# A change to a kernel

A Trainium2 kernel in raw Bass. Each change is traced through the code before it is run; then its result is given, and at the end why.

## The inputs

From the reference program:

~~~python
D_MODEL = 1024
BATCH = 1
SEQ = 1024
DEPTH = 1
D_MIX = D_MODEL
NSA_HEADS = 8
NSA_KV_HEADS = 2
NSA_HEAD_DIM = 64
NSA_WIDTH = NSA_HEADS * NSA_HEAD_DIM
NSA_KV_WIDTH = NSA_KV_HEADS * NSA_HEAD_DIM
CMP_LEN = 32
CMP_STRIDE = 16
CMP_HIDDEN = 2 * NSA_HEAD_DIM
SLC_BLOCK = 64
SLC_TOPN = 16
WINDOW = 512
Q_BLOCK = 128
HG_HEADS = 4
HG_KEY_DIM = 128
HG_VAL_DIM = 128
HG_WIDTH = HG_HEADS * HG_VAL_DIM
HG_CHUNK = 64
ROPE_THETA = 500000.0
ROT_DIM = NSA_HEAD_DIM // 4
D_FF = 4 * D_MODEL
EPS = 1e-6
NEG = -1e30
IN_SPLITS = (NSA_WIDTH, NSA_KV_WIDTH, NSA_KV_WIDTH, NSA_KV_WIDTH, NSA_KV_WIDTH,
             NSA_KV_WIDTH, NSA_KV_WIDTH, NSA_HEADS * 3,
             HG_HEADS * HG_KEY_DIM, HG_HEADS * HG_KEY_DIM, HG_WIDTH, HG_WIDTH)
D_IN = sum(IN_SPLITS)
kernel_name = 'hymba_nsa_hgrn2_block'
_drawn_inputs = setup_inputs
def setup_inputs(seed: int = 0) -> dict:
    key = jax.random.key(seed)
    ks = jax.random.split(key, 18)
    f32 = jnp.float32
    def w(k, shape, fan_in):
        return jax.random.normal(k, shape, f32) * fan_in ** -0.5
    def gain(k, shape):
        return 1.0 + 0.02 * jax.random.normal(k, shape, f32)
    L = DEPTH
    return {
        'x': jax.random.normal(ks[0], (BATCH, SEQ, D_MODEL), f32),
        'attn_norm': gain(ks[1], (L, D_MODEL)),
        'w_in': w(ks[2], (L, D_MODEL, D_IN), D_MODEL),
        'q_norm': gain(ks[3], (L, NSA_HEAD_DIM)),
        'k_norm': gain(ks[4], (L, NSA_HEAD_DIM)),
        'cmp_pe_k': 0.02 * jax.random.normal(ks[5], (L, CMP_LEN, NSA_HEAD_DIM), f32),
        'cmp_w1_k': w(ks[6], (L, CMP_LEN * NSA_HEAD_DIM, CMP_HIDDEN), CMP_LEN * NSA_HEAD_DIM),
        'cmp_w2_k': w(ks[7], (L, CMP_HIDDEN, NSA_HEAD_DIM), CMP_HIDDEN),
        'cmp_pe_v': 0.02 * jax.random.normal(ks[8], (L, CMP_LEN, NSA_HEAD_DIM), f32),
        'cmp_w1_v': w(ks[9], (L, CMP_LEN * NSA_HEAD_DIM, CMP_HIDDEN), CMP_LEN * NSA_HEAD_DIM),
        'cmp_w2_v': w(ks[10], (L, CMP_HIDDEN, NSA_HEAD_DIM), CMP_HIDDEN),
        'nsa_out_norm': gain(ks[11], (L, NSA_WIDTH)),
        'hgrn_lb': 0.5 * jax.random.normal(ks[12], (L + 1, HG_HEADS * HG_KEY_DIM), f32),
        'hgrn_out_norm': gain(ks[13], (L, HG_VAL_DIM)),
        'w_out': w(ks[14], (L, D_MIX, D_MODEL), D_MIX),
        'mlp_norm': gain(ks[15], (L, D_MODEL)),
        'w_mlp_in': w(ks[16], (L, D_MODEL, D_FF), D_MODEL),
        'w_mlp_out': w(ks[17], (L, D_FF, D_MODEL), D_FF),
    }
def setup_inputs(seed=0):
    import zlib
    import numpy as np
    out = dict(_drawn_inputs(seed))
    spreads = {}
    factors = {'attn_norm': 3.052,
     'q_norm': 7.249,
     'k_norm': 8.0,
     'cmp_pe_k': 47.903,
     'nsa_out_norm': 36.96,
     'hgrn_out_norm': 7.829,
     'mlp_norm': 11.148,
     'cmp_pe_v': 8.0}
    for name, (base, spread) in spreads.items():
        noise = np.random.default_rng([zlib.crc32(name.encode()), seed]).standard_normal(out[name].shape)
        drawn = base * np.exp(spread * noise) if base else spread * noise
        out[name] = __import__('jax').numpy.asarray(drawn.astype(out[name].dtype))
    for name, factor in factors.items():
        out[name] = (out[name] * factor).astype(out[name].dtype)
    return out
~~~

## The kernel

This version passes the check below. Parts that the changes do not touch are left out, as marked.

~~~python
import numpy as np
import concourse.bass as bass
from concourse import mybir
F32 = mybir.dt.float32
F32R = mybir.dt.float32r
BF16 = mybir.dt.bfloat16
I32 = mybir.dt.int32
ALU = mybir.AluOpType
ACT = mybir.ActivationFunctionType
AX = mybir.AxisListType.X
P = 128
S = 1024
D = 1024
NT = S // P
KC = D // P
NH, NG, DK = 8, 2, 64
# ... lines 17 to 24 left out
BW = 512
EPS = 1e-6
NEG = -1e30
Q0, KC0, VC0, KS0, VS0, KW0, VW0, GT0 = 0, 512, 640, 768, 896, 1024, 1152, 1280
NSAW = 1304
HQ0, HI0 = NSAW, NSAW + 1024
NHEADCOL = KW0 // DK + NG
# ... lines 32 to 37 stand in the diff
def constants():
    pos = np.arange(S, dtype=np.float32)
    inv = (np.float32(500000.0) ** (-np.arange(0, 16, 2, dtype=np.float32) / np.float32(16))).astype(np.float32)
    ang = (pos[:, None] * inv[None, :]).astype(np.float32)
    rope = np.concatenate([np.cos(ang), np.sin(ang)], axis=1).astype(np.float32)
    i = np.arange(P)
    eye = np.eye(P, dtype=np.float32)
# ... lines 45 to 60 left out
class Steps:
    def __init__(self, sem):
        self.sem, self.base, self.n = sem, 0, 0
    def mark(self, ins):
        self.n += 1
        return ins.then_inc(self.sem, 1)
    def now(self):
        return self.base + self.n
    def wait(self, eng):
        eng.wait_ge(self.sem, self.now())
    def enter(self, trip, per):
        self.start, self.per = self.base + self.n, per
        self.base, self.n = trip * per + self.start, 0
    def leave(self, trips):
        assert self.n == self.per, (self.n, self.per)
        self.base, self.n = self.start + trips * self.per, 0
class Items:
# ... lines 78 to 118 left out
        self.banks, self.before = [], []
# ... lines 120 to 129 left out
    def pair(self, j):
# ... lines 131 to 136 left out
        for half in range(2):
# ... lines 138 to 149 left out
def program(nc, x, attn_norm, w_in, q_norm, k_norm, cmp_pe_k, cmp_w1_k, cmp_w2_k, cmp_pe_v, cmp_w1_v,
# ... lines 151 to 154 left out
    def sb(name, shape, dt, offset=None):
        if offset is None:
            n = 2 if dt == BF16 else 4
            for k in shape[1:]:
                n *= k
            n = (n + 31) // 32 * 32
            offset = at["small"]
            at["small"] += n
        return nc.alloc_sbuf_tensor_at(name, list(shape), dt, offset=base + offset)
    HT_H = sb("hT_high", [P, KC, S], F32R, 0)
    HT_L = sb("hT_low", [P, KC, S], F32R, 32768)
    RING = 4
    w_raw = sb("w_raw", [P, RING, BW], F32, 65536)
    w_high = sb("w_high", [P, RING, BW], F32R, 73728)
    w_low = sb("w_low", [P, RING, BW], F32R, 81920)
    NSA_AT, FM_AT, HV_AT = 90112, 131840, 164608
    nsa = sb("nsa", [P, NT, NSAW], F32, NSA_AT)
# ... lines 172 to 179 stand in the diff
    hsum, hrs_a, hrs_t, hrstd = (sb(n, [P, NT, 20], F32, HV_AT + 11264 + 640 * i)
                                 for i, n in enumerate(("h_sums", "h_rsqrt_a", "h_rsqrt_t", "h_rstd")))
    w1 = sb("cmp_w1", [P, 2, CMP_STEPS, P], F32, HV_AT)
    pairs = sb("cmp_tokens", [P, 2, NG, S // 2 + CMP_STEPS], F32, HV_AT + 16384)
    KS_H = sb("k_high", [P, 2, NG, S], F32R, 0)
    KS_L = sb("k_low", [P, 2, NG, S], F32R, 16384)
    QT = sb("q_stack", [P, 2, S], F32R, 32768)
    probs = sb("probs", [P, P_SLOTS, S], F32, 65536)
# ... lines 188 to 211 left out
    rope = sb("rope", [P, NT, 16], F32)
    eye = sb("eye", [P, P], F32)
    qg = sb("q_gain", [P, DK], F32)
    kg = sb("k_gain", [P, DK], F32)
    gates = sb("gates", [P, NT, 24], F32)
    valid = sb("valid", [P, NT], F32)
    ssq, rs_a, rs_t, rstd = (sb(n, [P, 64], F32) for n in ("sums_of_squares", "rsqrt_a", "rsqrt_t", "rstd"))
    ssq2 = sb("sums_of_halves", [P, 2, NT], F32)
    eps = sb("eps", [P, 1], F32)
# ... lines 221 to 226 stand in the diff
    negmax = sb("negmax", [P, 34], F32, 63488)
    rsums = sb("row_sums", [P, 2, NT, 2], F32, 63648)
    coef = sb("coef", [P, 2, NT, 2], F32, 63776)
    cmx = sb("cmp_max", [P, 3, NT], F32, 63904)
# ... lines 231 to 233 left out
    kc = sb("cmp_k", [P, NG, NCP], F32)
    vc = sb("cmp_v", [P, 2, NG, DK], F32)
    assert base + at["small"] <= nc.sbuf_usable_end, (base, at["small"], nc.sbuf_usable_end)
    ps = nc.alloc_psum_tensor("ps", [P, 8, BW], F32)
    ps_bf = None
    def sem(name):
# ... lines 240 to 245 stand in the diff
    w_split = sem("w_split")
    w_used = sem("w_used")
    sums_ready = sem("sums_ready")
    logs_ready = sem("logs_ready")
    root_ready = sem("root_ready")
    norm_step = sem("norm_step")
    rows_ready = sem("rows_ready")
    rowsT_done = sem("rowsT_done")
    rows_high = sem("rows_high")
    rows_low = sem("rows_low")
    proj_full = sem("proj_full")
    proj_out = sem("proj_out")
# ... lines 258 to 313 left out
    sqd = sem("hidden_squared")
    h_high = sem("hidden_high_ready")
    h_low = sem("hidden_low_ready")
# ... lines 317 to 323 stand in the diff
    def load_chunk(eng, n, j, src, width=BW, first=False):
        if not first:
            eng.wait_ge(w_split, n + j - RING + 1)
        eng.dma_start(w_raw[:, j % RING, 0:width], src).then_inc(w_loaded[j % RING], 16)
    def split_chunk(eng, n, n4, j, width=BW, first=False):
        s = j % RING
        eng.wait_ge(w_loaded[s], (n4 + j // RING + 1) * 16)
        if not first:
            eng.wait_ge(w_used, n + j - RING + 1)
# ... lines 333 to 335 left out
        eng.tensor_tensor(w_low[:, s, 0:width], w_raw[:, s, 0:width],
                          w_high[:, s, 0:width].bitcast(F32), ALU.subtract).then_inc(w_split, 1)
    def three_passes(out_ap, a_hl, b_hl, first, last):
        ins = None
# ... lines 340 to 342 left out
    def chunk_signals(ins, b, k, full):
        if b == 7:
            ins.then_inc(w_used, 1)
        elif k == KC - 1:
            ins.then_inc(full, 1)
    def rows_chunk(pe, n, j, width, full, bank_free=None):
        s, k = j % RING, j % KC
        pe.wait_ge(w_split, n + j + 1)
        for t in range(NT):
            if k == 0 and bank_free is not None:
                bank_free(t)
            a = [h[:, k, t * P:(t + 1) * P] for h in (HT_H, HT_L)]
            b = [w[:, s, 0:width] for w in (w_high, w_low)]
            chunk_signals(three_passes(ps[:, t, 0:width], a, b, k == 0, k == KC - 1), t, k, full)
    def cols_chunk(pe, n, j, full, bank_free=None):
        s, k = j % RING, j % KC
        pe.wait_ge(w_split, n + j + 1)
        for b in range(8):
            c, half = divmod(b, 2)
            if k == 0 and bank_free is not None:
                bank_free(b)
# ... lines 364 to 396 stand in the diff
    head_bufs = [b[:, :, 0:NHEADCOL] for b in (hsum, hrs_a, hrs_t, hrstd)]
    def cols_of(a, b):
        return [x[:, a:b] for x in norm_bufs]
    def table_for(act, func):
        act.activation(unused[:], eps[:], func)
    def root_act(act, bufs, width):
        sums, _, log, root = bufs
        n = roots["act"] = roots["act"] + 1
        act.activation(log, sums, ACT.Ln, bias=eps[:, 0:1], scale=1.0 / width).then_inc(logs_ready, 1)
        act.wait_ge(logs_ready, n)
        act.activation(root, log, ACT.Exp, scale=-0.5).then_inc(root_ready, 1)
    def root_dve(dve, bufs, width):
        n = roots["dve"] = roots["dve"] + 1
        dve.wait_ge(root_ready, n)
        sums, a, t, r = bufs
        vnorm.mark(dve.tensor_scalar(a, sums, 1.0 / width, EPS, ALU.mult, ALU.add))
        vnorm.mark(dve.tensor_tensor(t, r, r, ALU.mult))
        vnorm.wait(dve)
        vnorm.mark(dve.tensor_tensor(t, t, a, ALU.mult))
        vnorm.wait(dve)
        vnorm.mark(dve.tensor_scalar(t, t, -0.5, 1.5, ALU.mult, ALU.add))
        vnorm.wait(dve)
        vnorm.mark(dve.tensor_tensor(r, r, t, ALU.mult))
        vnorm.wait(dve)
# ... lines 421 to 425 left out
    def pair_tokens(eng_copy, kv, b):
        for g in range(NG):
            for a in range(2):
                eng_copy(pairs[a * DK:(a + 1) * DK, kv, g, b * BW // 2:(b + 1) * BW // 2],
                         ps[g * DK:(g + 1) * DK, 1 + 2 * kv + b, a:BW:2]).then_inc(tok_pairs[b], 1)
# ... lines 431 to 467 left out
    w_in0 = w_in[0]
# ... lines 469 to 477 left out
    def fill_pe(N, bank0, source):
        for f in range(4):
            for q in range(4):
                ins = nc.tensor.transpose(ps[:, bank0 + f, q * P:(q + 1) * P], source(f, q), eye[:])
            ins.then_inc(rowsT_done, 1)
    def fill_act(act, N, bank0, high, gain):
        for f in range(4):
            act.wait_ge(rowsT_done, N + f + 1)
            act.activation(high(f), ps[:, bank0 + f, :], ACT.Copy, scale=gain(f)).then_inc(rows_high, 1)
    def fill_dve(dve, N, bank0, high, low, gain):
        for f in range(4):
            dve.wait_ge(rows_high, N + f + 1)
            dve.scalar_tensor_tensor(low(f), ps[:, bank0 + f, :], gain(f), high(f).bitcast(F32), ALU.mult, ALU.subtract)\
                .then_inc(rows_low, 1)
# ... lines 492 to 501 left out
    def mix_unit(u):
        part, blk, tg = u // 4, (u // 2) % 2, u % 2
        return part, blk, tg, 4 - 4 * (u % 2)
    Y_AT, O_AT, X_AT = 16, 24, 32
    with nc.Block() as block:
# ... lines 507 to 515 stand in the diff
                    for kv, w in enumerate((cmp_w1_k, cmp_w1_v)):
                        sp.dma_start(w1[:, kv, :, :], w[0].rearrange("(s p) h -> p s h", p=P)).then_inc(c2_loaded, 16)
                with sp.Fori(0, 2) as i:
                    n = (i + (1 + 2 * pair)) * KC
                    for j in range(KC):
                        load_chunk(sp, n, j, w_in0[j * P:(j + 1) * P, bass.ds(i * BW + col0, BW)])
            sp.wait_ge(w_used, 8 * len(blocks))
            sp.dma_start(masks[:], c_masks.bitcast(BF16)).then_inc(m_loaded, 16)
            sp.dma_start(cmask[:], c_cmask.bitcast(BF16)).then_inc(m_loaded, 16)
            sp.wait_ge(o_free, 72)
            sp.dma_start(tree[:, :, :].rearrange("p n t -> p (n t)"), c_tree).then_inc(t_loaded, 16)
            for m in range(16):
                if m == RING:
                    sp.wait_ge(q_up, 2)
                    sp.wait_ge(k_up, 2)
                    sp.wait_ge(f_up, 2)
                    for t in range(NT):
                        sp.dma_start(x1[:, t, :], x[0, t * P:(t + 1) * P, :]).then_inc(x2_loaded, 16)
                part, blk, k = m // 8, (m // 4) % 2, m % 4
                load_chunk(sp, W_OUT_AT, m, w_out[0, (4 * part + k) * P:(4 * part + k + 1) * P, blk * BW:(blk + 1) * BW])
            def load_hidden(i):
                n = hidden_chunk(i)
                for j in range(RING):
                    sp.wait_ge(w_split, n + (j - RING + 1))
# ... lines 540 to 542 left out
            def load_mlp_out(i, last=False):
                n = mlp_out_chunk(i) - (RING if last else 0)
                for j in range(RING):
                    half, fc = divmod(j, 2)
                    sp.wait_ge(w_split, n + (j - RING + 1))
# ... lines 548 to 554 left out
            for t in range(NT):
                sp.wait_ge(res_out, added(NFB) - NT + t + 1)
                sp.dma_start(out[0, t * P:(t + 1) * P, :], x1[:, t, :]).then_inc(out_sent, 16)
            sp.wait_ge(out_sent, 16 * NT)
        @block.gpsimd
        def _(pool):
# ... lines 561 to 569 left out
            def stage_head(n, slot, src):
                pool.tensor_copy(stage[:, slot, :, :, :], src.unsqueeze(2).to_broadcast([P, NT, 2, DK])).then_inc(stage_ready, 1)
# ... lines 572 to 587 left out
            def split_to(high, low, n, n4, j, used):
                pool.wait_ge(w_loaded[j], (n4 + 1) * 16)
                if used is not None:
                    pool.wait_ge(w_used, used + (j + 1))
                stand_alone(pool)
                pool.tensor_copy(high[:, j, :], w_raw[:, j, :]).then_inc(w_highs, 1)
# ... lines 594 to 596 left out
            for m in range(16):
                if m == 4:
                    pool.wait_ge(O_full, NT)
                    pool.wait_ge(rowsT_done, Y_AT + 8)
# ... lines 601 to 607 left out
            for j in range(RING):
                split_to(w2_high, w2_low, mlp_out_chunk(0), M4 + 2, j, MLP_AT - 4)
            with pool.Fori(1, NFB - 1) as i:
                for j in range(RING):
                    split_to(w_high, w_low, hidden_chunk(i + 1), i * 2 + (M4 + 1), j, hidden_chunk(i))
                for j in range(RING):
                    split_to(w2_high, w2_low, mlp_out_chunk(i), i * 2 + (M4 + 2), j, mlp_out_chunk(i - 1))
            for j in range(RING):
# ... lines 616 to 624 stand in the diff
                             (w2[:, 0, 0, :], cmp_w2_k[0]), (w2[:, 0, 1, :], cmp_w2_k[0]),
                             (w2[:, 1, 0, :], cmp_w2_v[0]), (lb_rows[:], hgrn_lb.rearrange("l (h d) -> (l h) d", d=P))):
                act.dma_start(dst, src).then_inc(c_loaded, 16)
            for dst, src in ((ycol[:], nsa_out_norm[0].rearrange("(k p) -> p k", p=P)),
                             (ocol[:], hgrn_out_norm[0].rearrange("(k p) -> p k", p=P)),
                             (g2col[:], mlp_norm[0].rearrange("(k p) -> p k", p=P))):
# ... lines 631 to 655 stand in the diff
                for t in range(NT):
                    evacuate(t, i + 1, nsa[:, t, bass.ds(i * BW, BW)])
            for t in range(NT):
                if t >= 2:
                    act.wait_ge(sq_summed, t - 1)
                else:
                    act.wait_ge(proj_out, 24)
                act.activation(sq[:, t % 2, :], nsa[:, t, 0:NHEADCOL * DK], ACT.Square).then_inc(sq_ready, 1)
            act.activation(gates[:, :, :], nsa[:, :, GT0:NSAW], ACT.Sigmoid).then_inc(gates_done, 1)
            act.wait_ge(sq_summed, NT)
            root_act(act, head_bufs, DK)
# ... lines 667 to 673 stand in the diff
            act.activation(lb[:, 0:2, :].rearrange("p a h -> p (a h)"), ps[:, 0, 64:64 + 2 * HH], ACT.Copy).then_inc(smallT_out, 1)
            act.wait_ge(hid_step, 3)
            act.activation(lb[:, 2:4, :], lb[:, 2:4, :], ACT.Exp).then_inc(lb_exp, 1)
            for kv in range(2):
                act.wait_ge(tokT_done, 2 * kv + 1)
                pair_tokens(lambda o, i: act.activation(o, i, ACT.Copy), kv, 0)
            for kv in range(2):
                act.wait_ge(hid_full, kv + 1)
                act.activation(cbias[:, kv:kv + 1], hid_all[kv][:, 0, CW - 1:CW], ACT.Copy).then_inc(cb_ready, 1)
                act.wait_ge(cb_ready, kv + 1)
                if kv:
                    act.wait_ge(hid_ready, 1)
                act.activation(hid_e, hid_ps[kv], ACT.Sigmoid, bias=cbias[:, kv:kv + 1]).then_inc(hid_sig, 1)
                act.wait_ge(cmp_full, kv + 1)
                if kv == 0:
                    act.activation(kc[:, :, :].rearrange("p g n -> p (g n)"), ps[:, 0, 0:P], ACT.Copy).then_inc(cmp_out, 1)
            act.wait_ge(pool_set, 2)
            for a in range(2):
                act.activation(vc[a * DK:(a + 1) * DK, a, :, :].rearrange("p g d -> p (g d)"),
                               ps[a * DK:(a + 1) * DK, 7, 0:P], ACT.Copy).then_inc(cmp_out, 1)
# ... lines 694 to 696 left out
            for m in range(8):
                act.wait_ge(t_full, m + 1)
                act.activation(key_stack(KS_H, m), ps[:, T_BANK + m % 2, :], ACT.Copy).then_inc(t_act, 1)
            for half in range(2):
                act.wait_ge(t_full, 8 + half + 1)
                act.activation(QT[:, 0, half * BW:(half + 1) * BW], ps[:, T_BANK + half, :], ACT.Copy).then_inc(t_act, 1)
            def out_act(act, c):
                act.wait_ge(O_full, c + 1)
                act.activation(hv[:, 0, c, :], ps[:, 2 + c % 2, :], ACT.Copy).then_inc(ho_out, 1)
                if c >= 2:
                    act.wait_ge(osum_ready, c - 1)
                act.activation(osq[c % 2], per_head(ps[:, 2 + c % 2, :]), ACT.Square).then_inc(osq_ready, 1)
            def att_act(g, pr):
                i = g * 2 + pr
                tb, ab, ib = i * len(it.groups) + FIRST, i * it.n_act + FIRST, i * len(it.items)
                def prep(hh):
                    for half, m in enumerate(it.prep[hh]):
                        act.wait_ge(t_full, tb + (m + 1))
                        act.activation(QT[:, hh, half * BW:(half + 1) * BW], ps[:, T_BANK + m % 2, :], ACT.Copy).then_inc(t_act, 1)
                def exponentials(j):
# ... lines 717 to 729 left out
                    act.activation(o, sv, ACT.Exp, bias=negmax[:, j:j + 1],
                                   accum_out=rsums[:, hh, t, int(kind == "win"):int(kind == "win") + 1]).then_inc(exp_done, 1)
# ... lines 732 to 760 left out
            for l in range(4, 7):
                b = 1 << l
                for cp in range(4):
                    u = level_unit(l, cp)
                    act.wait_ge(A_full, u + 1)
                    src = pair_banks(u).rearrange("p (m n c) -> p m n c", n=P // (2 * b), c=2 * b)
                    dst = flat(hA[:, 2 * cp:2 * cp + 2, :]).rearrange("p (m n c) -> p m n c", n=P // (2 * b), c=2 * b)
# ... lines 768 to 785 left out
            def squares2(blk):
                for t in range(NT):
# ... lines 788 to 790 left out
                    act.activation(junk2[:, t % 2, :], x1[:, t, blk * BW:(blk + 1) * BW], ACT.Square,
                                   accum_out=ssq2[:, blk, t:t + 1]).then_inc(sum2_ready, 1)
            def first_hidden_act(half):
                for c in range(2):
# ... lines 795 to 798 left out
                    else:
                        act.wait_ge(w_used, hidden_chunk(0) + RING)
                    act.activation(relu[:, b, :], ps[:, 4 + b, :], ACT.Relu).then_inc(m1_out, 1)
                    act.wait_ge(m1_out, n + 1)
                    act.activation(h1_H[:, 0, c, half * BW:(half + 1) * BW], relu[:, b, :], ACT.Square).then_inc(h_high, 1)
# ... lines 804 to 806 left out
            act.wait_ge(sums_ready, NT + 1)
            root_act(act, cols_of(48, 48 + NT), D)
            def hidden_act(i, par, c):
                for half in range(2):
# ... lines 811 to 813 left out
                    else:
                        act.wait_ge(w_used, hidden_chunk(i) + RING)
# ... lines 816 to 818 left out
                for half in range(2):
                    b = 2 * c + half
                    act.wait_ge(m1_out, i * 4 + (b + 1))
                    act.activation(h1_H[:, par, c, half * BW:(half + 1) * BW], relu[:, b, :], ACT.Square).then_inc(h_high, 1)
            with act.Fori(0, NFB // 2 - 1) as r:
                for par in range(2):
                    for c in range(2):
                        hidden_act(r * 2 + (par + 1), 1 - par, c)
            for c in range(2):
# ... lines 828 to 846 stand in the diff
                                  sq[:, t % 2, :].rearrange("p (h d) -> p h d", d=DK), AX, ALU.add).then_inc(sq_summed, 1)
            st = Steps(prep_step)
            st.mark(dve.tensor_scalar(qg[:], qg[:], DK ** -0.5, None, ALU.mult))
            dve.wait_ge(gates_done, 1)
# ... lines 851 to 887 stand in the diff
            hs.wait(dve)
            hs.mark(dve.tensor_tensor(lb[:, 2, :], lb[:, 0, :], lb[:, 4, :], ALU.subtract))
            hs.mark(dve.tensor_tensor(lb[:, 3, :], lb[:, 1, :], lb[:, 4, :], ALU.subtract))
            dve.wait_ge(lb_exp, 1)
            hs.mark(dve.tensor_tensor(lb[:, 4, :], lb[:, 2, :], lb[:, 3, :], ALU.add))
            hs.wait(dve)
            hs.mark(dve.reciprocal(lb[:, 4, :], lb[:, 4, :]))
            hs.wait(dve)
            hs.mark(dve.tensor_tensor(lb[:, 0, :], lb[:, 2, :], lb[:, 4, :], ALU.mult))
            hs.wait(dve)
            hs.mark(dve.tensor_scalar(lb[:, 1, :], lb[:, 0, :], -1.0, 1.0, ALU.mult, ALU.add))
            for kv in range(2):
                dve.wait_ge(tokT_done, 2 * kv + 2)
                pair_tokens(dve.tensor_copy, kv, 1)
            hs.mark(dve.memset(hid2, 0.0))
            for kv in range(2):
                dve.wait_ge(hid_sig, kv + 1)
                hs.wait(dve)
                if kv:
                    dve.wait_ge(cmp_full, 1)
                for a in range(2):
# ... lines 909 to 915 stand in the diff
                dve.wait_ge(t_act, m + 1)
                dve.tensor_tensor(key_stack(KS_L, m), ps[:, T_BANK + m % 2, :], key_stack(KS_H, m).bitcast(F32),
                                  ALU.subtract).then_inc(t_dve, 1)
            for half in range(2):
                dve.wait_ge(t_act, 8 + half + 1)
                q = QT[DK:P, 0, half * BW:(half + 1) * BW]
                dve.tensor_tensor(q, ps[DK:P, T_BANK + half, :], q.bitcast(F32), ALU.subtract).then_inc(t_dve, 1)
            at_ = Steps(att_step)
            def att_dve(g, pr):
                i = g * 2 + pr
                tb, ab, vb, ib = i * len(it.groups) + FIRST, i * it.n_act + FIRST, i * it.n_dve + FIRST, i * len(it.items)
                def prep(hh):
                    for half, m in enumerate(it.prep[hh]):
                        dve.wait_ge(t_act, ab + it.groups[m]["act_after"])
                        q = QT[DK:P, hh, half * BW:(half + 1) * BW]
                        dve.tensor_tensor(q, ps[DK:P, T_BANK + m % 2, :], q.bitcast(F32), ALU.subtract).then_inc(t_dve, 1)
                def maximum(j):
# ... lines 933 to 941 left out
                    at_.wait(dve)
                    dve.tensor_tensor(cdiff[:].rearrange("p (t n) -> p t n", n=NCP), sv,
                                      cmx[:, 0, :].unsqueeze(2).to_broadcast([P, NT, NCP]), ALU.subtract).then_inc(max_done, 1)
                def finalize(j):
# ... lines 946 to 950 left out
                    if kind == "cmp":
                        y = nsa[:, :, bass.ds(ycol, DK)]
                        at_.mark(dve.reciprocal(cmx[:, 2, :], cmx[:, 1, :]))
                        at_.wait(dve)
                        at_.mark(dve.tensor_tensor(cmx[:, 2, :], cmx[:, 2, :],
                                                   gates[:, :, bass.ds(head3, 1)].rearrange("p t a -> p (t a)"), ALU.mult))
                        at_.wait(dve)
                        dve.wait_ge(pv_done, ib + (j + 1))
                        dve.tensor_tensor(y, ps[:, it.banks[j][0], :].rearrange("p (t d) -> p t d", d=DK),
                                          cmx[:, 2, :].unsqueeze(2).to_broadcast([P, NT, DK]), ALU.mult).then_inc(o_free, 1)
# ... lines 961 to 1018 left out
            for l in range(len(LEVELS)):
                b = 1 << l
                for grp in range(2):
# ... lines 1022 to 1031 left out
                    f_ = products(l, grp).rearrange("p (n c) -> p n c", c=2)
# ... lines 1033 to 1035 left out
                    if l < 4:
                        for cp in range(2 * grp, 2 * grp + 2):
# ... lines 1038 to 1040 left out
                            dst = flat(hA[:, 2 * cp:2 * cp + 2, :]).rearrange("p (m n c) -> p m n c", n=P // (2 * b), c=2 * b)
# ... lines 1042 to 1072 left out
            def add_unit(u):
                part, blk, tg, b0 = mix_unit(u)
# ... lines 1075 to 1087 left out
            for c in range(NT - 1):
                if c < 3:
                    copy_kT(c + 4)
                if c >= 5:
                    tg = c - 5
# ... lines 1093 to 1127 left out
            dve.tensor_tensor(ssq[:, 48:48 + NT], ssq2[:, 0, :], ssq2[:, 1, :], ALU.add).then_inc(sums_ready, 1)
            root_dve(dve, cols_of(48, 48 + NT), D)
            mx.mark(dve.tensor_tensor(rs_t[:, 48:48 + NT], rstd[:, 48:48 + NT], rstd[:, 48:48 + NT], ALU.mult))
            mx.wait(dve)
            def hidden_dve(i, par, c):
                for half in range(2):
                    b = 2 * c + half
                    dve.wait_ge(m1_out, i * 4 + (b + 1))
                    dve.tensor_tensor(relu2[:, b, :], relu[:, b, :], relu[:, b, :], ALU.mult).then_inc(sqd, 1)
# ... lines 1137 to 1143 left out
            def add_group(i, g, last=False):
                half, tg = divmod(g, 2)
                for tt in range(4):
                    if tg == 0 or tt < 3:
                        dve.wait_ge(m2_full, i * 14 + (7 * half + 4 * tg + tt + 1))
                    else:
                        dve.wait_ge(w_used, mlp_out_chunk(i) - (RING if last else 0) + (2 * half + 2))
# ... lines 1151 to 1160 left out
            with dve.Fori(0, NFB // 2 - 1) as r:
                for par in range(2):
                    block_dve(r * 2 + par, par)
            block_dve(NFB - 2, 0)
            for g in range(4):
# ... lines 1166 to 1175 stand in the diff
                                        eye[0:CMP_STEPS, 0:CMP_STEPS])
                nc.tensor.transpose(ps[:, 0, 64:64 + 2 * HH], lb_rows[:], eye[0:2 * HH, 0:2 * HH]).then_inc(smallT, 1)
                pe.wait_ge(prep_done, 1)
                for kv in range(2):
                    for t in range(NT):
                        ins = nc.tensor.transpose(ps[:, 1 + 2 * kv + t // 4, (t % 4) * P:(t % 4 + 1) * P],
                                                  nsa[:, t, KC0 + kv * P:KC0 + (kv + 1) * P], eye[:])
# ... lines 1183 to 1186 left out
                for kv in range(2):
                    for b in range(2):
                        pe.wait_ge(tok_pairs[b], 4 * (kv + 1))
# ... lines 1190 to 1193 left out
                for kv in range(2):
                    pe.wait_ge(hid_ready, kv + 1)
                    h2 = hid2.rearrange("p (g a n) -> p g a n", g=NG, a=2)
                    if kv == 0:
                        nc.tensor.matmul(ps[:, 0, 0:P].rearrange("p (g n) -> p g n", g=NG), w2[:, 0, :, :].rearrange("p a d -> p (a d)"),
                                         h2[:, :, 0, :], start=True, stop=True).then_inc(cmp_full, 1)
                    else:
                        for g in range(NG):
                            ins = nc.tensor.matmul(ps[:, 7, g * DK:(g + 1) * DK], h2[:, g, :, :].rearrange("p a n -> p (a n)"),
# ... lines 1203 to 1214 stand in the diff
                    blk = i + (1 + 2 * pair)
                    for j in range(KC):
                        if pair == 1:
                            cols_chunk(pe, blk * KC, j, proj_full, freed(blk))
                        else:
                            rows_chunk(pe, blk * KC, j, BW, proj_full, freed(blk))
            pe.wait_ge(proj_out, 8 * len(blocks))
# ... lines 1222 to 1383 left out
            def fill_y(tg):
                if tg == 0:
                    pe.wait_ge(KT_ready, NT - 1)
                else:
                    pe.wait_ge(rows_low, Y_AT + 4)
# ... lines 1389 to 1405 left out
            def mix_pe(u, middle=None):
                part, blk, tg, b0 = mix_unit(u)
                hi, lo = ((w_high, w_low), (w2_high, w2_low))[(u // 2) % 2]
                for k in range(4):
                    m = 4 * (u // 2) + k
                    pe.wait_ge(w_split, W_OUT_AT + m + 1)
                    for tt in range(4):
                        t = 4 * tg + tt
                        a = [h[:, 4 * part + k, t * P:(t + 1) * P] for h in (HT_H, HT_L)]
                        ins = three_passes(ps[:, b0 + tt, :], a, [w[:, k, :] for w in (hi, lo)], k == 0, k == 3)
                        if tg == 1 and tt == 3:
                            ins.then_inc(w_used, 1)
                        elif k == 3:
                            ins.then_inc(wo_full, 1)
# ... lines 1420 to 1426 stand in the diff
                pe.wait_ge(res_out, 16 + 4 * n + 4)
                d, tg = divmod(n, 2)
                fill_pe(X_AT + 4 * n, (4, 0, 4, 0)[n], lambda f, q: x1[:, 4 * tg + q, (4 * d + f) * P:(4 * d + f + 1) * P])
            pe.wait_ge(rows_low, Y_AT + 8)
# ... lines 1431 to 1435 left out
            pe.wait_ge(rows_low, O_AT + 4)
            mix_pe(2, lambda: fill_o(1))
            pe.wait_ge(rows_low, O_AT + 8)
# ... lines 1439 to 1443 left out
            pe.wait_ge(rows_low, X_AT + 4)
            mix_pe(6, lambda: fill_x1(1))
            pe.wait_ge(rows_low, X_AT + 8)
            mix_pe(7, lambda: fill_x1(2))
            pe.wait_ge(rows_low, X_AT + 12)
            def first_hidden_pe(c, half):
                for j in range(RING):
                    pe.wait_ge(w_split, hidden_chunk(0) + (j + 1))
                    for a in range(2):
# ... lines 1453 to 1456 left out
                        if c == 1 and a == 1 and half == 1:
                            ins.then_inc(w_used, 1)
# ... lines 1459 to 1463 left out
            pe.wait_ge(rows_low, X_AT + 16)
# ... lines 1465 to 1479 left out
            def group_pe(i, par, g, last=False):
                half, tg = divmod(g, 2)
# ... lines 1482 to 1541 left out
~~~

## The check

Each version is built for the chip and then run in the instruction-level simulator with its race detector on. The run must end, and the outputs must be finite and agree with the reference within bounds. A version can fail by a data race, a semaphore race, a deadlock, NaN or inf, wrong values, a read of memory that it has not written, or a refusal by the build. The simulator fills memory that was never written with NaN and refuses most reads of bytes that still belong to an earlier tile. The race detector takes semaphore waits and drains, with what follows from them, as order. Queue order serves between TensorE's matmuls and transposes, except in the row-tile case below; on another engine it does not order a compute instruction's write after an earlier compute instruction's read, whatever the distance. It also counts as data races, when nothing orders them, two engines on one PSUM bank and 32-partition quadrant, reads included; two matmuls from different row tiles of one tiling mode into one bank and quadrant; and two Pool instructions in which different Q7 cores both read or both write the same 16 partitions, the cores being counted from each operand's start partition. A wait on an engine's compute instruction covers its earlier compute instructions. Most reads of SBUF or PSUM bytes last written under another tensor's name are refused, padding included.

## Change 1, to the kernel above

~~~diff
--- before.py
+++ after.py
@@ -32,6 +32,7 @@
 TAIL = NSAW - 2 * BW
 LEVELS = [64, 32, 16, 8, 4, 2, 1]
 FB = 256
+EARLY_ROWS = 2
 NFB = FF // FB
 def as_bf16(a):
     return np.ascontiguousarray((a.view(np.uint32) >> 16).astype(np.uint16))
@@ -172,8 +173,7 @@
     fm = sb("hgrn_qf", [P, 2, NT, HH, P], F32, FM_AT)
     hv = sb("hgrn_vg", [P, 2, NT, HH * P], F32, HV_AT)
     x_in = sb("x_in", [P, NT, D], F32, NSA_AT)
-    row = sb("normed_rows", [P, 2, D], F32, FM_AT)
-    gain_row = sb("attn_gain", [P, D], F32, FM_AT + 8192)
+    R = sb("row_roots_as_rows", [P, S], F32, HV_AT + 24832)
     junk = sb("squares", [P, 2, D], F32, FM_AT + 12288)
     sq = sb("head_squares", [P, 2, NHEADCOL * DK], F32, HV_AT)
     rtmp = sb("rope_products", [P, 4, 14 * 8], F32, HV_AT + 9216)
@@ -221,6 +221,7 @@
     ycol = sb("nsa_gain_columns", [P, HH], F32)
     ocol = sb("hgrn_gain_column", [P, 1], F32)
     g2col = sb("mlp_gain_columns", [P, KC], F32)
+    gcol = sb("attn_gain_columns", [P, KC], F32)
     unused = sb("unused", [P, 1], F32)
     pe_sb = sb("pe_rows", [CMP_STEPS, 2, P], F32, 197376)
     lb_rows = sb("lb_rows", [2 * HH, P], F32, 197376 + 1024)
@@ -240,6 +241,10 @@
         return nc.alloc_semaphore(name)
     x_loaded = [sem(f"x_loaded{t}") for t in range(NT)]
     c_loaded = sem("constants_loaded")
+    e_loaded = sem("eye_and_attn_gain_loaded")
+    R_full = sem("row_roots_transposed")
+    R_out = sem("row_roots_out")
+    fm_done = sem("feature_rows_done")
     pool_set = sem("pool_set")
     w_loaded = [sem(f"w_loaded{i}") for i in range(RING)]
     w_highs = sem("w_highs")
@@ -317,7 +322,7 @@
     m2_full = sem("mlp_out_full")
     out_sent = sem("out_sent")
     waits_passed = [sem("pool_waits_passed"), sem("dve_waits_passed")]
-    NCONST = 15
+    NCONST = 13
     def stand_alone(eng):
         eng.sem_inc(waits_passed[eng is nc.vector])
     chunk_no = {"sp": 0, "pool": 0, "pe": 0}
@@ -364,33 +369,6 @@
             a = [w[:, s, c * P:(c + 1) * P] for w in (w_high, w_low)]
             r = [h[:, k, half * BW:(half + 1) * BW] for h in (HT_H, HT_L)]
             chunk_signals(three_passes(ps[:, b, :], a, r, k == 0, k == KC - 1), b, k, full)
-    def transpose_rows(pe, r, t, src):
-        pe.wait_ge(rows_ready, NT * r + t + 1)
-        for j in range(2):
-            n = 2 * t + j
-            if n >= 4:
-                pe.wait_ge(rows_low, 16 * r + n - 3)
-            for q in range(4):
-                c = 4 * j + q
-                ins = nc.tensor.transpose(ps[:, n % 4, q * P:(q + 1) * P], src[:, t % 2, c * P:(c + 1) * P], eye[:])
-            ins.then_inc(rowsT_done, 1)
-    def hT_slice(h, j, t):
-        return h[:, 4 * j:4 * j + 4, t * P:(t + 1) * P]
-    def bank4(b):
-        return ps[:, b, :].rearrange("p (q c) -> p q c", q=4)
-    def high_half(act, r, n, j, t):
-        act.wait_ge(rowsT_done, 16 * r + n + 1)
-        nc.scalar.activation(hT_slice(HT_H, j, t), bank4(n % 4), ACT.Copy).then_inc(rows_high, 1)
-    def low_half(dve, r, n, j, t):
-        dve.wait_ge(rows_high, 16 * r + n + 1)
-        nc.vector.tensor_tensor(hT_slice(HT_L, j, t), bank4(n % 4), hT_slice(HT_H, j, t).bitcast(F32),
-                                ALU.subtract).then_inc(rows_low, 1)
-    def high_rows(act, r, t):
-        for j in range(2):
-            high_half(act, r, 2 * t + j, j, t)
-    def low_rows(dve, r, t):
-        for j in range(2):
-            low_half(dve, r, 2 * t + j, j, t)
     roots = {"act": 0, "dve": 0}
     vnorm = Steps(norm_step)
     norm_bufs = (ssq, rs_a, rs_t, rstd)
@@ -507,9 +485,12 @@
         @block.sync
         def _(sp):
             for t in range(NT):
+                if t == 6:
+                    for j in range(RING):
+                        load_chunk(sp, 0, j, w_in0[j * P:(j + 1) * P, 2 * BW:NSAW], TAIL, first=True)
                 sp.dma_start(x_in[:, t, :], x[0, t * P:(t + 1) * P, :]).then_inc(x_loaded[t], 16)
-            for j in range(KC):
-                load_chunk(sp, 0, j, w_in0[j * P:(j + 1) * P, 2 * BW:NSAW], TAIL, first=j < RING)
+            for j in range(RING, KC):
+                load_chunk(sp, 0, j, w_in0[j * P:(j + 1) * P, 2 * BW:NSAW], TAIL)
             for pair, col0 in enumerate((0, HQ0, HI0)):
                 if pair == 2:
                     sp.wait_ge(prep_done, 1)
@@ -616,9 +597,10 @@
                 split_to(w2_high, w2_low, MLP_AT + 4 + 8 * (NFB - 1), M4 + 2 * NFB - 1, j, mlp_out_chunk(NFB - 2))
         @block.scalar
         def _(act):
-            for dst, src in ((rope[:, :, :], c_rope.rearrange("(t p) c -> p t c", p=P)), (eye[:], c_eye),
+            act.dma_start(eye[:], c_eye).then_inc(e_loaded, 16)
+            act.dma_start(gcol[:], attn_norm[0].rearrange("(k p) -> p k", p=P), allow_slow_non_contiguous=True).then_inc(e_loaded, 16)
+            for dst, src in ((rope[:, :, :], c_rope.rearrange("(t p) c -> p t c", p=P)),
                              (valid[:], c_valid),
-                             (gain_row[:], attn_norm[0].partition_broadcast(P)),
                              (qg[:], q_norm[0].partition_broadcast(P)), (kg[:], k_norm[0].partition_broadcast(P)),
                              (pe_sb[:, 0, :], cmp_pe_k[0].rearrange("(s a) d -> s (a d)", a=2)),
                              (pe_sb[:, 1, :], cmp_pe_v[0].rearrange("(s a) d -> s (a d)", a=2)),
@@ -631,25 +613,27 @@
                 act.dma_start(dst, src, allow_slow_non_contiguous=True).then_inc(c_loaded, 16)
             act.wait_ge(pool_set, 1)
             table_for(act, ACT.Ln)
-            for g in range(2):
-                for t in range(4 * g, 4 * g + 4):
-                    act.wait_ge(x_loaded[t], 16)
-                    act.activation(junk[:, t % 2, :], x_in[:, t, :], ACT.Square, accum_out=ssq[:, t:t + 1])\
-                        .then_inc(sums_ready, 1)
-                    act.wait_ge(sums_ready, t + 1)
-                root_act(act, cols_of(4 * g, 4 * g + 4), D)
-                if g:
-                    for t in range(4):
-                        high_rows(act, 0, t)
-            for t in range(4, NT):
-                high_rows(act, 0, t)
-            def evacuate(b, blk, dst, func=ACT.Copy):
-                if b < 7:
-                    act.wait_ge(proj_full, blk * 7 + b + 1)
+            act.wait_ge(e_loaded, 32)
+            for tg in range(2):
+                for k in range(KC):
+                    act.wait_ge(rowsT_done, KC * tg + k + 1)
+                    act.activation(HT_H[:, k, tg * BW:(tg + 1) * BW], ps[:, k, :], ACT.Copy, scale=gcol[:, k:k + 1])\
+                        .then_inc(rows_high, 1)
+            for t in range(NT):
+                act.wait_ge(x_loaded[t], 16)
+                if t >= 2:
+                    act.wait_ge(sums_ready, t - 1)
+                act.activation(junk[:, t % 2, :], x_in[:, t, :], ACT.Square, accum_out=ssq[:, t:t + 1])\
+                    .then_inc(sums_ready, 1)
+            act.wait_ge(sums_ready, NT)
+            root_act(act, cols_of(0, NT), D)
+            act.wait_ge(norm_step, 5)
+            def evacuate(t, blk, dst, func=ACT.Copy):
+                if t < 7:
+                    act.wait_ge(proj_full, blk * 7 + t + 1)
                 else:
                     act.wait_ge(w_used, (blk + 1) * KC)
-                act.activation(dst, ps[:, b, 0:dst.shape[-1]] if len(dst.shape) == 2 else
-                               ps[:, b, :].rearrange("p (c t) -> p c t", t=P), func).then_inc(proj_out, 1)
+                act.activation(dst, ps[:, t, 0:dst.shape[-1]], func, scale=rstd[:, t:t + 1]).then_inc(proj_out, 1)
             for t in range(NT):
                 evacuate(t, 0, nsa[:, t, 2 * BW:NSAW])
             with act.Fori(0, 2) as i:
@@ -667,7 +651,9 @@
             for i, func in enumerate((ACT.Silu, ACT.Sigmoid)):
                 for b in range(8):
                     c, half = divmod(b, 2)
-                    evacuate(b, i + 3, fm[:, i, 4 * half:4 * half + 4, c, :], func)
+                    act.wait_ge(proj_out, 24 + 8 * i + b + 1)
+                    f_ = fm[:, i, 4 * half:4 * half + 4, c, :]
+                    act.activation(f_, f_, func).then_inc(fm_done, 1)
             act.wait_ge(smallT, 1)
             pe_rows = ps[:, 0, 0:2 * CMP_STEPS].rearrange("p (k s) -> p k s", k=2).unsqueeze(2).to_broadcast([P, 2, NG, CMP_STEPS])
             act.activation(pairs[:, :, :, S // 2:], pe_rows, ACT.Copy).then_inc(smallT_out, 1)
@@ -828,19 +814,28 @@
                 hidden_act(NFB - 1, 1, c)
         @block.vector
         def _(dve):
+            dve.wait_ge(e_loaded, 32)
+            for tg in range(2):
+                for k in range(KC):
+                    dve.wait_ge(rows_high, KC * tg + k + 1)
+                    high = HT_H[:, k, tg * BW:(tg + 1) * BW]
+                    dve.scalar_tensor_tensor(HT_L[:, k, tg * BW:(tg + 1) * BW], ps[:, k, :], gcol[:, k:k + 1], high.bitcast(F32),
+                                             ALU.mult, ALU.subtract).then_inc(rows_low, 1)
+            root_dve(dve, cols_of(0, NT), D)
+            for half in range(2):
+                dve.wait_ge(R_full, half + 1)
+                dve.tensor_copy(R[:, half * BW:(half + 1) * BW], ps[:, 6 + half, :]).then_inc(R_out, 1)
+            def scaled_features(i):
+                for b in range(8):
+                    c, half = divmod(b, 2)
+                    if b < 7:
+                        dve.wait_ge(proj_full, (i + 3) * 7 + b + 1)
+                    else:
+                        dve.wait_ge(w_used, (i + 4) * KC)
+                    dve.tensor_tensor(fm[:, i, 4 * half:4 * half + 4, c, :], ps[:, b, :].rearrange("p (c t) -> p c t", t=P),
+                                      R[:, half * BW:(half + 1) * BW].rearrange("p (c t) -> p c t", t=P), ALU.mult)\
+                        .then_inc(proj_out, 1)
             dve.wait_ge(c_loaded, 16 * NCONST)
-            def rows(t):
-                if t >= 2:
-                    dve.wait_ge(rowsT_done, 2 * (t - 1))
-                dve.scalar_tensor_tensor(row[:, t % 2, :], x_in[:, t, :], rstd[:, t:t + 1], gain_row[:],
-                                         ALU.mult, ALU.mult).then_inc(rows_ready, 1)
-            for g in range(2):
-                root_dve(dve, cols_of(4 * g, 4 * g + 4), D)
-                for t in range(4 * g, 4 * g + 4):
-                    rows(t)
-                    if t:
-                        low_rows(dve, 0, t - 1)
-            low_rows(dve, 0, NT - 1)
             for t in range(NT):
                 dve.wait_ge(sq_ready, t + 1)
                 dve.tensor_reduce(hsum[:, t, 0:NHEADCOL],
@@ -851,37 +846,43 @@
             g0 = gates[:, :, :].rearrange("p t (h b) -> p t h b", b=3)[:, :, :, 0]
             st.mark(dve.tensor_tensor(g0, g0, valid[:].unsqueeze(2).to_broadcast([P, NT, NH]), ALU.mult))
             root_dve(dve, head_bufs, DK)
-            with dve.Fori(0, NT) as t:
-                st.enter(t, 16)
-                qv = nsa[:, bass.ds(t, 1), 0:KC0].rearrange("p a (h d) -> p (a h) d", d=DK)
-                kv = nsa[:, bass.ds(t, 1), KC0:GT0].rearrange("p a (b c) -> p (a b) c", b=3)[:, :, 0:NG * DK]\
-                    .rearrange("p b (g d) -> p b g d", d=DK)
-                qr = hrstd[:, bass.ds(t, 1), 0:NH].rearrange("p a h -> p (a h)").unsqueeze(2).to_broadcast([P, NH, DK])
-                kr = hrstd[:, bass.ds(t, 1), NH:20].rearrange("p a (b c) -> p (a b) c", c=4)[:, :, 0:NG]\
-                    .unsqueeze(3).to_broadcast([P, 3, NG, DK])
-                st.mark(dve.tensor_tensor(qv, qv, qr, ALU.mult))
-                st.mark(dve.tensor_tensor(kv, kv, kr, ALU.mult))
-                st.wait(dve)
-                st.mark(dve.tensor_tensor(qv, qv, qg[:].unsqueeze(1).to_broadcast([P, NH, DK]), ALU.mult))
-                st.mark(dve.tensor_tensor(kv, kv, kg[:].unsqueeze(1).unsqueeze(1).to_broadcast([P, 3, NG, DK]), ALU.mult))
-                st.wait(dve)
-                for part in range(2):
-                    if part == 0:
-                        ra, rb = qv[:, :, 0:8], qv[:, :, 8:16]
-                        co, si = (rope[:, bass.ds(t, 1), 8 * i:8 * i + 8].to_broadcast([P, NH, 8]) for i in range(2))
-                        tm = [rtmp[:, i, 0:64].rearrange("p (h e) -> p h e", e=8) for i in range(4)]
-                    else:
-                        ra, rb = kv[:, :, :, 0:8], kv[:, :, :, 8:16]
-                        co, si = (rope[:, bass.ds(t, 1), 8 * i:8 * i + 8].unsqueeze(1).to_broadcast([P, 3, NG, 8]) for i in range(2))
-                        tm = [rtmp[:, i, 64:112].rearrange("p (b g e) -> p b g e", g=NG, e=8) for i in range(4)]
-                    for i, (u, v_) in enumerate(((ra, co), (rb, si), (rb, co), (ra, si))):
-                        st.mark(dve.tensor_tensor(tm[i], u, v_, ALU.mult))
+            def head_rows(t0, n):
+                with dve.Fori(0, n) as r:
+                    t = r + t0
+                    st.enter(r, 16)
+                    qv = nsa[:, bass.ds(t, 1), 0:KC0].rearrange("p a (h d) -> p (a h) d", d=DK)
+                    kv = nsa[:, bass.ds(t, 1), KC0:GT0].rearrange("p a (b c) -> p (a b) c", b=3)[:, :, 0:NG * DK]\
+                        .rearrange("p b (g d) -> p b g d", d=DK)
+                    qr = hrstd[:, bass.ds(t, 1), 0:NH].rearrange("p a h -> p (a h)").unsqueeze(2).to_broadcast([P, NH, DK])
+                    kr = hrstd[:, bass.ds(t, 1), NH:20].rearrange("p a (b c) -> p (a b) c", c=4)[:, :, 0:NG]\
+                        .unsqueeze(3).to_broadcast([P, 3, NG, DK])
+                    st.mark(dve.tensor_tensor(qv, qv, qr, ALU.mult))
+                    st.mark(dve.tensor_tensor(kv, kv, kr, ALU.mult))
                     st.wait(dve)
-                    st.mark(dve.tensor_tensor(ra, tm[0], tm[1], ALU.subtract))
-                    st.mark(dve.tensor_tensor(rb, tm[2], tm[3], ALU.add))
-                st.wait(dve)
-            st.leave(NT)
+                    st.mark(dve.tensor_tensor(qv, qv, qg[:].unsqueeze(1).to_broadcast([P, NH, DK]), ALU.mult))
+                    st.mark(dve.tensor_tensor(kv, kv, kg[:].unsqueeze(1).unsqueeze(1).to_broadcast([P, 3, NG, DK]), ALU.mult))
+                    st.wait(dve)
+                    for part in range(2):
+                        if part == 0:
+                            ra, rb = qv[:, :, 0:8], qv[:, :, 8:16]
+                            co, si = (rope[:, bass.ds(t, 1), 8 * i:8 * i + 8].to_broadcast([P, NH, 8]) for i in range(2))
+                            tm = [rtmp[:, i, 0:64].rearrange("p (h e) -> p h e", e=8) for i in range(4)]
+                        else:
+                            ra, rb = kv[:, :, :, 0:8], kv[:, :, :, 8:16]
+                            co, si = (rope[:, bass.ds(t, 1), 8 * i:8 * i + 8].unsqueeze(1).to_broadcast([P, 3, NG, 8]) for i in range(2))
+                            tm = [rtmp[:, i, 64:112].rearrange("p (b g e) -> p b g e", g=NG, e=8) for i in range(4)]
+                        for i, (u, v_) in enumerate(((ra, co), (rb, si), (rb, co), (ra, si))):
+                            st.mark(dve.tensor_tensor(tm[i], u, v_, ALU.mult))
+                        st.wait(dve)
+                        st.mark(dve.tensor_tensor(ra, tm[0], tm[1], ALU.subtract))
+                        st.mark(dve.tensor_tensor(rb, tm[2], tm[3], ALU.add))
+                    st.wait(dve)
+                st.leave(n)
+            head_rows(0, EARLY_ROWS)
+            scaled_features(0)
+            head_rows(EARLY_ROWS, NT - EARLY_ROWS)
             dve.tensor_copy(qg[:, 0:1], qg[:, 0:1]).then_inc(prep_done, 1)
+            scaled_features(1)
             hs = Steps(hid_step)
             dve.wait_ge(smallT_out, 2)
             hs.mark(dve.tensor_tensor(lb[:, 4, :], lb[:, 0, :], lb[:, 1, :], ALU.max))
@@ -909,7 +910,7 @@
                     ins = dve.scalar_tensor_tensor(hid2.rearrange("p (g a n) -> p g a n", g=NG, a=2)[:, :, a, 0:NCMP],
                                                    hid_ps[kv], cbias[:, kv:kv + 1], hid_e, ALU.add, ALU.mult)
                     ins.then_inc(hid_ready, 1) if a else hs.mark(ins)
-            dve.wait_ge(proj_out, 40)
+            dve.wait_ge(fm_done, 16)
             for h in range(HH):
                 dve.tensor_scalar(fm[:, 1, :, h, :], fm[:, 1, :, h, :], lb[:, 1, h:h + 1], lb[:, 0, h:h + 1], ALU.mult, ALU.add)
             for m in range(8):
@@ -1166,10 +1167,17 @@
                 add_group(NFB - 1, g, True)
         @block.tensor
         def _(pe):
-            pe.wait_ge(c_loaded, 16 * NCONST)
+            pe.wait_ge(e_loaded, 32)
             for t in range(NT):
-                transpose_rows(pe, 0, t, row)
+                pe.wait_ge(x_loaded[t], 16)
+                for k in range(KC):
+                    if t == 4:
+                        pe.wait_ge(rows_low, k + 1)
+                    ins = nc.tensor.transpose(ps[:, k, (t % 4) * P:(t % 4 + 1) * P], x_in[:, t, k * P:(k + 1) * P], eye[:])
+                    if t % 4 == 3:
+                        ins.then_inc(rowsT_done, 1)
             def compress_pe(pe):
+                pe.wait_ge(c_loaded, 16 * NCONST)
                 pe.wait_ge(proj_out, 40)
                 for kv in range(2):
                     nc.tensor.transpose(ps[:, 0, kv * CMP_STEPS:(kv + 1) * CMP_STEPS], pe_sb[:, kv, :],
@@ -1203,12 +1211,28 @@
                                                    w2[:, 1, 0, :], start=True, stop=True)
                         ins.then_inc(cmp_full, 1)
                 pe.wait_ge(cmp_out, 3)
-            pe.wait_ge(rows_low, 2 * NT)
             for j in range(KC):
-                rows_chunk(pe, 0, j, TAIL, proj_full)
+                rows_chunk(pe, 0, j, TAIL, proj_full, lambda b: pe.wait_ge(rows_low, KC + b + 1))
+            def freed_rows(blk):
+                def wait(b):
+                    pe.wait_ge(proj_out, (blk - 1) * 8 + (b + 1))
+                    if blk == 1 and b == 2:
+                        pe.wait_ge(proj_out, 8)
+                        pe.wait_ge(norm_step, 5)
+                        for t in range(NT):
+                            ins = nc.tensor.transpose(ps[:, 6 + t // 4, (t % 4) * P:(t % 4 + 1) * P],
+                                                      rstd[:, t:t + 1].to_broadcast([P, P]), eye[:])
+                            if t % 4 == 3:
+                                ins.then_inc(R_full, 1)
+                    if blk == 1 and b >= 6:
+                        pe.wait_ge(R_out, b - 5)
+                return wait
+            for blk in (1, 2):
+                for j in range(KC):
+                    rows_chunk(pe, blk * KC, j, BW, proj_full, freed_rows(blk))
             def freed(blk):
                 return lambda b: pe.wait_ge(proj_out, (blk - 1) * 8 + (b + 1))
-            for pair in range(3):
+            for pair in range(1, 3):
                 if pair == 2:
                     compress_pe(pe)
                 with pe.Fori(0, 2) as i:
@@ -1420,7 +1444,7 @@
                     if k == 1 and middle:
                         middle()
             def fill_o(tg):
-                pe.wait_ge(rows_ready, NT + 4 * tg + 4)
+                pe.wait_ge(rows_ready, 4 * tg + 4)
                 pe.wait_ge(res_out, 4 * tg + 4)
                 fill_pe(O_AT + 4 * tg, 4 - 4 * tg, lambda f, q: hv[:, 0, 4 * tg + q, f * P:(f + 1) * P])
             def fill_x1(n):
~~~

### Trace

1. The hunks in order.
- `EARLY_ROWS = 2`.
- `row` and `gain_row` go. `R` [P, 1024] F32 arrives at HV_AT+24832.
- `gcol` [P, 8], from the small area.
- Semaphores `e_loaded`, `R_full`, `R_out`, `fm_done`.
- NCONST goes from 15 to 13.
- The row transpose and split helpers go.
- SP: four w chunks move ahead of x tiles 6 and 7.
- ACT DMAs: eye and gcol go on `e_loaded`; gain_row goes.
- ACT: gain-scaled high halves from banks 0-7, squares, one root, and `evacuate` with `scale=rstd`.
- ACT features: an in-place function on `fm`.
- DVE: low halves, root, copies into `R`, `scaled_features`.
- DVE: the head loop is cut into 2 and 6 trips.
- DVE: `proj_out` 40 becomes `fm_done` 16.
- PE: transposes of raw x, `rstd` transposes into banks 6 and 7, blocks 1 and 2 unrolled.
- `fill_o` drops NT from its count.

2. Algebra. HT now holds x^T times the gain, and rstd is a factor per token. Row blocks apply it as `func, scale=rstd[:, t:t + 1]`, where ScalarE computes func(scale * in). Column blocks multiply by `R` before Silu or Sigmoid. Both equal the former normalised product, up to rounding.

3. Constants. The `c_loaded` list is rope, valid, qg, kg, two pe rows, three w2 and lb_rows, which is 10. With ycol, ocol and g2col it is 13, equal to NCONST. `e_loaded` gets two DMAs, and every waiter asks for the full 32, so a partial count cannot pass. PE no longer waits on constants at the start. Its first printed readers of pe_sb, lb_rows and w2 are in `compress_pe`, which begins with `pe.wait_ge(c_loaded, 16 * NCONST)`.

4. Transposes. For t=0..3, PE writes bank k, columns (t%4)*128, and increments `rowsT_done` at t=3, giving 1..8. ACT waits for 8*tg+k+1, reads bank k and raises `rows_high`. DVE waits for the same count and reads bank k. At t=4 PE waits `rows_low` k+1 before rewriting bank k, so both readers are done. At t=7 the counts go to 9..16. No two engines hold one bank. All three semaphores end at 16, the value that `Y_AT` = 16 assumes.

5. Block 0. Chunk 0 at bank b waits `rows_low` 8+b+1. Trip b=0 waits for 9, which covers both token halves of k=0 in HT_H and HT_L and frees bank 0. Trip b=7 waits for 16, so chunks 1..7 find every k written. Closed.

6. x_in shares bytes with `nsa`. Could an evacuation overwrite x_in while it is read? PE's reads precede the matmul behind `proj_full` 1. ACT's own square reads are covered by `act.wait_ge(sums_ready, NT)`. The DMAs were awaited. `junk` alternates slots, with `sums_ready` t-1 before reuse at t=2 (value 1) and t=7 (value 6). `ssq` is complete before the root.

7. `norm_step`. `root_dve` marks a, t, t, t, r, which is 5. ACT and PE wait for 5, so rstd is final. Later marks come from DVE only and cannot meet the 5 early. `roots` counts each side once, so the two sides agree.

8. `R`. At block 1, chunk 0, b=2, PE waits `proj_out` 8, so block 0 has left banks 6 and 7, and then `norm_step` 5. Does this close a cycle? Evacuating block 0 needs `proj_full` 1..7 and `w_used` 8, all issued before, and `norm_step` 5 from DVE, which needs only ACT's root. DVE then waits `R_full`, and PE raises it before b=6. No cycle. DVE copies bank 6 after `R_full` 1 while PE writes bank 7. Matmuls into 6 and 7 wait `R_out` 1 and 2. Banks 0 and 1 have open groups, but the transposes touch other banks.

9. The operand `rstd[:, t:t + 1].to_broadcast([P, P])` is fp32 in SBUF with partition step one row and a zero free step. Its transpose places rstd of token t*128+c in column c on every partition, so bank 6 holds tokens 0-511. The Trainium skill gives a column-step range only for fast weight load, which excludes fp32; zero is no outlier there. Whether the builder has a stricter test is not shown.

10. `R` is written and later read by DVE. The Trainium skill's VectorE page says that queue order does not make such a read safe. Which wait orders it? `scaled_features(0)` comes after DVE's waits on `sq_ready`. ACT squares only after `proj_out` 24, which needs block 1 banks 6 and 7, which PE wrote after `R_out` 2. The chain closes it.

11. Bytes of `R`. w1 takes 2*16*128*4 = 16384. `pairs` takes 2*2*528*4 = 8448 and ends at HV_AT+24832, exactly where `R` starts. `R` ends at +28928, within hv (32768). sq, rtmp and the h buffers end by +13824. hv belongs to blocks 5 and 6; the printed chain makes ACT pass `proj_out` 40 in the feature loop before that, so the `R` reads are done. Placements in lines 188-211 are left out. Any later hid work on DVE comes after `smallT_out` 2, which also follows `proj_out` 40.

12. `proj_out` has two incrementers. ACT makes 1..24; DVE's first feature follows `sq_ready`, hence 24. DVE makes 25..40; ACT's hv evacuations follow its wait for 40. Trips: i=0, b=0 waits 25; i=1, b=7 waits 40. No mixed count. PE block 3 waits 17..24, block 4 waits 25..32. `scaled_features(0)` waits `proj_full` 22..28 (7 banks) and `w_used` 32; i=1 waits 29..35 and 40. They match `chunk_signals`.

13. `fm`. DVE writes each piece from one PSUM and one SBUF input, both viewed [P,4,128], which is legal. ACT applies its function in place after that piece's count. DVE's next edit of fm[:,1] waits `fm_done` 16. `junk` bytes inside fm were written by ACT before `root_ready`, which DVE awaited. PE's wait for 56 comes after ACT's feature loop too.

14. Head loop. One trip marks 2+2+2*(4+2) = 16. `enter(r,16)` starts from base+n, `leave(2)` adds 32, and the second call starts there for 6 trips and adds 96. Rows are r+0 and r+2, covering 0..7. Each trip ends in `st.wait`, so rtmp is free. `prep_done` follows all eight.
 
15. Possible deadlock: PE block 4 needs `scaled_features(0)`, which DVE reaches after two head rows. `compress_pe` needs 40 and `prep_done`; DVE sets `prep_done` and then runs features 1, fed by block 4, whose weights SP loads before its own `prep_done` wait. The early w loads are chunks 0..3 with `first=True`; chunks 4..7 wait `w_split` 1..4 as before. Free.

16. `rows_ready` loses its first 8 increments, and `fill_o` loses NT. Other users would be in left-out lines; none is printed. Small-area growth is 32 bytes; the total cannot be formed. Four more semaphores are added.

17. Forecast: no printed fault was found. The riskiest new access is DVE's read of `R` after its own write under reuse of banks 6 and 7. It is closed by `pe.wait_ge(R_out, b - 5)` together with `act.wait_ge(proj_out, 24)` ahead of `sq_ready`. Residual doubt lies in the zero-step transpose operand and in left-out waits. A pass is expected.

Verdict before the run: it passes the check (chance of passing: 83 in 100).

### Result

The version passed the check.

## Why change 1 passed

A near version deadlocked:

~~~text
DeadlockException: Deadlock detected!
simulate(): machine quiescent with 29 timeline(s) still parked — deadlock:
  core 0 I-2041: parked on SemWait { wait: SyncWait { sync_type: semaphore, id: 126, ant_name: Some("rowsT_done"), wait_mode: sem_ge_imm, wait_value: Some(25), wait_reg: None }, receive_overhead_ns: 8 }
  core 0 I-3688: parked on SemWait { wait: SyncWait { sync_type: semaphore, id: 127, ant_name: Some("rows_high"), wait_mode: sem_ge_imm, wait_value: Some(25), wait_reg: None }, receive_overhead_ns: 7 }
[cut]
~~~

From that version to this one:

~~~diff
--- before.py
+++ after.py
@@ -1445,5 +1445,5 @@
                         middle()
             def fill_o(tg):
-                pe.wait_ge(rows_ready, NT + 4 * tg + 4)
+                pe.wait_ge(rows_ready, 4 * tg + 4)
                 pe.wait_ge(res_out, 4 * tg + 4)
                 fill_pe(O_AT + 4 * tg, 4 - 4 * tg, lambda f, q: hv[:, 0, 4 * tg + q, f * P:(f + 1) * P])
~~~

The easiest place to break is the `rows_ready` count. Change 1 deletes `rows(t)`, whose `.then_inc(rows_ready, 1)` raised the semaphore once per tile, 8 times, before the later producer started. In the kernel before the change, those 8 increments are what let `fill_o` wait for `NT + 4 * tg + 4`, that is 12 and 16. With them gone, the same progress is 4 and 8, and the change writes `pe.wait_ge(rows_ready, 4 * tg + 4)`.

The near version differs in that line alone. It still asks for 12, a value the remaining increments never reach. PE therefore never issues `fill_pe(O_AT + 4 * tg, ...)`. With `O_AT` 24, its first increment would take `rowsT_done` to 25. The message shows a wait for `rowsT_done` 25, likely `fill_act` at f=0, and one for `rows_high` 25, likely `fill_dve` behind it. PE's own wait lies in the cut part or is not named.

The deciding rule comes from the code and the message: a `wait_ge` passes only if the program increments that far. The later producer's lines are left out. The passing run shows that it reaches 8.

The other numbering stays intact: `rowsT_done`, `rows_high` and `rows_low` each still end the opening at 16, as `Y_AT` assumes.

The trace in hindsight. The forecast was right. Step 16 touched the deciding place: "`rows_ready` loses its first 8 increments, and `fill_o` loses NT". It did not put 12 and 16 against 4 and 8, nor say that the old wait could never be met; step 17 ranked `R` first instead. Step 4 correctly kept the base of 16 for the other three semaphores.

Step 16 rested on left-out lines for the remaining `rows_ready` increments; steps 9 and 11 left the builder's tests and unseen placements open. The run settles that the build accepts the zero-step transpose operand, that the space suffices and that no deadlock remains. It says nothing of a chip.

To carry over. When a change deletes a block that increments a semaphore still used later, subtract its increments from every later absolute wait on that semaphore, and check that the new target is both reachable and the same point of progress.
